# State-space mixer, MLP, gated recurrence and MLP over 512 tokens

A Trainium2 kernel in Tile, and a series of changes to it. Each change is traced through the code, then its result is given.

The kernel runs a state-space layer, an MLP with an embedding gate, a gated recurrence and a second MLP with a gate on 512 tokens, held in `acc` as four chunks of 128. Most weights arrive by DMA in `raw` tiles, ScalarE and VectorE split each into a high and a low F32R part, and `mm3` adds three products of those parts in a PSUM bank. The MLP's second matrix product uses seven block products: `half_blocks` and `weight_sums` form the sums and `block_product` issues the products. Tiles come from tagged pools with fixed slot counts, and the tile framework makes every wait from the reads and writes of each tile. The order of TensorE is left to the scheduler, except inside `manual_schedule`, where TensorE keeps the order of the code.

## The inputs

The reference program's inputs, by name, type and shape:

~~~text
x: float32 [1, 512, 1024]
p: float32 [2, 1, 512, 256]
ssd_w_in: float32 [1, 1024, 5152]
ssd_conv_w: float32 [1, 4, 3072]
ssd_conv_b: float32 [1, 3072]
ssd_dt_bias: float32 [1, 32]
ssd_a_log: float32 [1, 32]
ssd_d: float32 [1, 32]
ssd_norm_w: float32 [1, 2048]
ssd_w_out: float32 [1, 2048, 1024]
hgrn_w_in: float32 [1, 1024, 4096]
hgrn_lower_bounds: float32 [1, 1024]
hgrn_norm_w: float32 [1, 128]
hgrn_w_out: float32 [1, 1024, 1024]
ln_g: float32 [2, 2, 1024]
ln_b: float32 [2, 2, 1024]
mlp_w1: float32 [2, 1024, 4096]
mlp_w2: float32 [2, 4096, 1024]
ple_w_proj: float32 [2, 256, 1024]
ple_w_gate: float32 [2, 1024, 1024]
~~~

## The kernel

This version passes the check below. Parts that the changes do not touch are left out, as marked.

~~~python
from contextlib import ExitStack
import numpy as np
import concourse.bass as bass
from concourse import mybir
from concourse._compat import with_exitstack
F32 = mybir.dt.float32
F32R = mybir.dt.float32r
U8 = mybir.dt.uint8
AF = mybir.ActivationFunctionType
ALU = mybir.AluOpType
PSUM = bass.MemoryType.PSUM
P = 128
T = 512
NCH = 4
D = 1024
DI = 2048
NG = 4
FF = 4096
PLE = 256
ALPHA = 4.0 ** 0.25
EPS = 1e-5
LEAD = 100
RAWS = 3
FIRST = 1000
SOON = 40
TURN = 200
PERIODS = ("TTTTTTTT",) + 3 * ("TTQTQTQTQTQTQTQ",) + ("QQQQQQQ",)
SUMS = (150, 300, 300, 300)
JOBS = "q0 q1 v0 q2 q3 g0 q4 q5 v1 q6 q7 g1 o".split()
LEADIN = 6.0
GAPS = (6.0, 12.0, 9.0, 9.0), (11.0, 10.0, 10.0, 10.0), (12.0, 11.0, 11.0, 11.0), (10.0, 9.0, 5.0, 4.0), (4.0, 4.0, 5.0, 0.0)
CONSTS = dict(ident=P, triu=P, eps=1, convw=96, convb=24, dskip=16, snw=16, dtc=2, hlb=8, hnw=1)
@with_exitstack
def trunk(ctx: ExitStack, tc, a):
    nc = tc.nc
    pool = lambda name, bufs, **kw: ctx.enter_context(tc.tile_pool(name=name, bufs=bufs, **kw))
    cpool = pool("consts", 1)
    raws = pool("raws", RAWS)
    whip = pool("whip", 6)
    wlop = pool("wlop", 6)
    b8 = pool("b8", 9)
    accp = pool("accp", 1)
    w4 = pool("w4", 2)
    sm = pool("sm", 2)
    pad = pool("pad", 1)
    psj = pool("psj", 4, space=PSUM)
    pst = pool("pst", 1, space=PSUM)
    psy = pool("psy", 1, space=PSUM)
    psm = pool("psm", 1, space=PSUM)
    uid = [0]
    def nm(s):
        uid[0] += 1
        return f"{s}_{uid[0]}"
    def mk(p, shape, tag, dt=F32, **kw):
        return p.tile(list(shape), dt, tag=tag, name=nm(tag), **kw)
    def f32(t):
        return t.bitcast(F32)
    two = dict(cv=2, cm=2, cbm=2, pv=2)
    mlp = dict(r=8, blk=2, sg=2)
    bufs = dict(ssd=dict(two, xs=3, sz=3, btok=2, xdt=2, xw=2, ecs=2, ss=2), mlp0=mlp, hgrn=dict(qx=2, f=2, k=4, qo=2, qt=4, xc=2, gg=2, tot=4, sc=2, scd=2, btok=2), mlp1=mlp)
    phase = []
    def begin(name):
        if phase:
            phase[1].__exit__(None, None, None)
            phase.clear()
        phase.append(tc.tile_pool(name=name, bufs=1, reuse_waits="tile"))
        phase.append(phase[0].__enter__())
        phase.reverse()
        phase.append(bufs[name])
    def tmp(tag, shape, dt=F32):
        return mk(phase[0], shape, tag, dt, bufs=phase[2].get(tag, 1))
    def bank(p, tag):
        return mk(p, [P, T], tag)
    def bc(ap, axis, n):
        v = ap.unsqueeze(axis)
        shape = list(v.shape)
        shape[axis] = n
        return v.to_broadcast(shape)
    def unit(src, lead=LEAD):
        n = src.shape[1]
        with tc.high_priority(offset=lead):
            raw = mk(raws, [P, 1024], "raw")
            nc.sync.dma_start(raw[:, :n], src)
        return split(raw[:, :n], lead)
    def split(f, lead=LEAD):
        n = f.shape[1]
        with tc.high_priority(offset=lead):
            hi = mk(whip, [P, 1024], "whi", F32R)
            nc.scalar.copy(hi[:, :n], f)
            lo = mk(wlop, [P, 1024], "wlo", F32R)
            nc.vector.tensor_sub(lo[:, :n], f, f32(hi[:, :n]))
        return hi, lo
    def mm3(out, sh, sl, mh, ml, start, stop, **kw):
        nc.tensor.matmul(out, sh, mh, start=start, stop=False, **kw)
        nc.tensor.matmul(out, sh, ml, start=False, stop=False, **kw)
        nc.tensor.matmul(out, sl, mh, start=False, stop=stop, **kw)
    class Split:
        def __init__(self, n):
            self.hi = [mk(b8, [P, 4, T], "b8", F32R) for _ in range((n + 3) // 4)]
            self.lo = [mk(b8, [P, 4, T], "b8", F32R) for _ in range((n + 3) // 4)]
        def h(self, k, sl=slice(0, T)):
            return self.hi[k // 4][:, k % 4, sl]
        def l(self, k, sl=slice(0, T)):
            return self.lo[k // 4][:, k % 4, sl]
    def project(src, xs, ps, m=P, tok=slice(0, T)):
        hi, lo = src
        for k in range(8):
            c = slice(k * m, (k + 1) * m)
            mm3(ps[:m, tok], hi[:, c], lo[:, c], xs.h(k, tok), xs.l(k, tok), k == 0, k == 7)
    nc.gpsimd.memset(mk(pad, [P, 16], "pad"), 0.0)
    begin("ssd")
    acc = mk(accp, [P, NCH, D], "acc")
    zero = tmp("y", [P, P])
    with tc.high_priority(offset=FIRST + 100):
        nc.vector.memset(zero, 0.0)
        rest = bank(psm, "pm")
        for i in range(8):
            nc.tensor.matmul(rest[:, 0:P], zero, zero, start=True, stop=True)
    x_s = Split(8)
    early = [(mk(whip, [P, 4, 256], "whi", F32R), mk(wlop, [P, 4, 256], "wlo", F32R)) for _ in range(2)]
    with tc.high_priority(offset=FIRST):
# ... lines 122 to 152 left out
    def ln_params(i):
        g = mk(w4, [P, D], "a")
        b = mk(w4, [P, D], "b")
        nc.sync.dma_start(g, a["ln"][2 * i : 2 * i + 1, :].to_broadcast([P, D]))
        nc.sync.dma_start(b, a["ln"][2 * i + 1 : 2 * i + 2, :].to_broadcast([P, D]))
        return g, b
# ... lines 159 to 182 left out
    def transpose_split(src, dst, c):
# ... lines 184 to 189 left out
        for q, pt in enumerate(pts):
            v = pt.rearrange("p (j t) -> p j t", j=4)
            h = dst.hi[q][:, :, sl]
            with tc.high_priority(offset=TURN):
                nc.scalar.copy(h, v)
                nc.vector.tensor_sub(dst.lo[q][:, :, sl], v, f32(h))
    def out_part(units, n, xs, c, h, first, scale, last=False, sums=None):
        sl = slice(c * P, (c + 1) * P)
        ps = bank(psj, "pj")
# ... lines 199 to 203 left out
        with tc.high_priority(offset=SOON if last else 0):
# ... lines 205 to 210 left out
            else:
                nc.vector.tensor_add(d, ps, d)
    def out_project(w, xs, first, after=None, turned=None, sums=None, scale=None):
        if after is not None:
            units = [unit(w[i]) for i in range(4)]
            for c in range(NCH):
                for h in range(2):
                    out_part(units[2 * h : 2 * h + 2], 4, xs, c, h, first, scale, True, sums)
                after(c)
                turned(c)
        else:
            for h in range(2):
                units = [unit(w[2 * h + i]) for i in range(2)]
                for c in range(NCH):
                    out_part(units, 4, xs, c, h, first, scale)
    def norm(i, junk=lambda: tmp("sg", [P, T])):
        gb = ln_params(i)
        h_s = Split(8)
        sums = mk(sm, [P, NCH, 2], "lnsum") if i else None
        def chunk(c):
            with tc.high_priority(offset=SOON if c < 2 or i % 2 == 0 else 0):
                layer_norm(c, gb, sums, junk)
        return h_s, chunk, lambda c: transpose_split(acc[:, c, :], h_s, c), sums
    def half_blocks(blk, z0, z1, p):
        ks = slice(2 * p, 2 * p + 2)
        a11, a12, a21, a22 = z0[:, :, 256:], z1[:, :, 256:], z0[:, :, :256], z1[:, :, :256]
        def put(name, f):
            hi, lo = blk[name][:, 0, ks, :], blk[name][:, 1, ks, :]
            nc.scalar.copy(hi, f)
            nc.vector.tensor_sub(lo, f, f32(hi))
        put("a11", a11)
        put("a22", a22)
        nc.vector.tensor_add(a22, a21, a22)
        put("a12", a12)
        nc.vector.tensor_sub(a21, a11, a21)
        nc.vector.tensor_sub(a11, a22, a11)
        nc.vector.tensor_sub(a12, a12, a11)
        put("s2", a11)
        put("s3", a21)
        put("s1", a22)
        put("s4", a12)
    def weight_sums(w, lead):
        t = [[None, None] for _ in range(4)]
        def load(i, u, src):
            t[i][u] = tmp("r", [P, 1024])
            nc.sync.dma_start(t[i][u], src)
        with tc.high_priority(offset=lead):
            for u in range(2):
                load(0, u, w[0][1][u])
# ... lines 260 to 267 left out
        return t
    def block_product(w, blk, lead, first, after=None, turns=None, sums=None):
        t1, t2, t3, t4 = weight_sums(w, lead)
        seen = set() if first else {(i, j) for i in range(2) for j in range(2)}
        banks = {}
        def product(x, f, name, start, i, j, turns=None):
            us = [split(v) if f in (t1, t2, t3, t4) else unit(v) for v in f]
            if start:
                banks[name] = [bank(psy, "py%d" % c) if name == "x" else bank(psj, "pj") for c in range(2)]
            t = blk[x]
            for c in range(2):
                ps = banks[name][c]
                sl = slice(c * P, (c + 1) * P)
                for k in range(4):
                    hi, lo = us[k // 2]
                    ks = slice((k % 2) * 512, (k % 2 + 1) * 512)
                    w_ = hi[:, ks], lo[:, ks]
                    mm3(ps, t[:, 0, k, sl], t[:, 1, k, sl], *w_, start and k == 0, k == 3, skip_group_check=True)
                    if turns and (c, k) == (0, 3):
                        turns()
                d = acc[:, 2 - 2 * i + c, j * 512 : (j + 1) * 512]
                with tc.high_priority(offset=SOON if after else 0):
                    if after and f in (w[1][0], t1, t4, w[1][1]):
                        nc.vector.tensor_tensor_reduce(
                            d, ps, d, 1.0, 0.0, ALU.add, ALU.add, sums[:, 2 - 2 * i + c, j : j + 1]
                        )
                    elif (i, j) in seen:
                        nc.vector.tensor_add(d, ps, d)
                    else:
                        nc.vector.scalar_tensor_tensor(d, d, ALPHA, ps, ALU.mult, ALU.add)
            seen.add((i, j))
        p1 = lambda: product("a11", w[0][0], "x", True, 0, 0)
        p2 = lambda: product("a12", w[1][0], "z", True, 0, 0)
        p6 = lambda: product("s2", t2, "x", False, 1, 0)
        p7 = lambda: product("s3", t3, "y", True, 1, 1)
        p5 = lambda: product("s1", t1, "x", False, 1, 1)
        p4 = lambda: product("a22", t4, "y", False, 1, 0)
        p3 = lambda: product("s4", w[1][1], "x", False, 0, 1, turns)
        for f in (p1, p7, p6, p4, p5, p2, p3) if after else (p1, p2, p6, p7, p5, p4, p3):
            f()
            if after and f is p5:
                after(0), after(1)
            if after and f is p3:
                after(2), after(3)
            yield
    def mlp_and_gate(layer, h_s, last):
        w1, w2 = a[f"w1_{layer}"], a[f"w2_{layer}"]
        blocks = {}
        def hidden(g):
            names = ("a11", "a12", "a22", "s1", "s2", "s3", "s4")
            blocks[g] = {
                n: tmp("blk", [P, 2, 4, 256], F32R) if n in ("s3", "s4") else mk(b8, [P, 2, 4, 256], "b8", F32R)
                for n in names
            }
            for p in range(2):
                tiles = [4 * (2 * g + r) + 2 * p + i for r in range(2) for i in range(2)]
                us = []
                if g == p == 0:
                    for m in tiles:
                        us.append((unit(w1[m]), bank(psj, "pj")))
                        project(us[-1][0], h_s, us[-1][1], tok=slice(0, 256))
                zs = []
                for r in range(2):
                    z = mk(w4, [P, 2, T], "ab"[r])
                    for i in range(2):
                        if us:
                            u, ps = us[2 * r + i]
                            project(u, h_s, ps, tok=slice(256, 512))
                        else:
                            ps = bank(psj, "pj")
                            project(unit(w1[tiles[2 * r + i]]), h_s, ps)
                        nc.scalar.activation(z[:, i], ps, AF.Relu)
                        if i == 1:
                            nc.scalar.activation(z, z, AF.Square)
                            zs.append(z)
                            if r == 1:
                                half_blocks(blocks[g], *zs, p)
                        yield
        for g, period in enumerate(PERIODS):
            if g < 4:
                tiles = hidden(g)
            if g > 0:
                if g == 4:
                    h_s, after, turned, sums = norm(2 * layer + 1)
                    p_s = (mk(w4, [P, 2, T], "a", F32R), mk(w4, [P, 2, T], "b", F32R))
                    praw = mk(raws, [P, 1024], "raw")
                    nc.sync.dma_start(praw, a[f"pT_{layer}"].rearrange("p k t -> p (k t)"))
                    praw = praw.rearrange("p (k t) -> p k t", k=2)
                    nc.scalar.copy(p_s[0], praw)
                    nc.vector.tensor_sub(p_s[1], praw, f32(p_s[0]))
                w = [[[w2[8 * g - 8 + 4 * i + 2 * j + u] for u in range(2)] for j in range(2)] for i in range(2)]
                products = block_product(w, blocks.pop(g - 1), SUMS[g - 1], g == 1, *((after, lambda: turned(0), sums) if g == 4 else ()))
            for op in period:
                next(tiles if op == "T" else products)
        x_n = None if last else Split(8)
        late = []
        def turn(h, c):
            sl = slice(c * P, (c + 1) * P)
            pt = bank(pst, "pt")
            for j in range(4):
                nc.tensor.transpose(pt[:, j * P : (j + 1) * P], acc[:, c, h * 512 + j * P : h * 512 + (j + 1) * P], ident)
            v = pt.rearrange("p (j t) -> p j t", j=4)
            hh = x_n.hi[h][:, :, sl]
            nc.scalar.copy(hh, v)
            nc.vector.tensor_sub(x_n.lo[h][:, :, sl], v, f32(hh))
        pps = {}
        def proj(c, pu):
            pp = pps[c] = bank(*((psj, "pj") if c > 1 and pps else (psy, "py%d" % (c % 2))))
            for k in range(2):
                ks = slice(k * 512, (k + 1) * 512)
                mm3(pp, p_s[0][:, k, c * P : (c + 1) * P], p_s[1][:, k, c * P : (c + 1) * P], pu[0][:, ks], pu[1][:, ks], k == 0, k == 1)
        for h in range(2):
            pu = unit(a[f"wp_{layer}"][h])
            gu = [unit(a[f"wg_{layer}"][4 * h + j]) for j in range(4)]
            for c in range(NCH):
                sl = slice(c * P, (c + 1) * P)
                if h == c == 0:
                    for i in range(NCH):
                        proj(i, pu)
                        if i == 1:
                            turned(1)
                if h == 1:
                    proj(c, pu)
                pp = pps.pop(c)
                pg = bank(psj, "pj")
                sg = tmp("sg", [P, T])
                parts = 2 if last and h == 1 and c == NCH - 1 else 1
                for i in range(parts):
                    n = 512 // parts
                    if i:
                        pg = bank(psj, "pj")
                    cs = slice(i * n, (i + 1) * n)
                    for k in range(8):
                        ks = slice((k % 2) * 512 + i * n, (k % 2) * 512 + (i + 1) * n)
                        mh, ml = gu[k // 2][0][:, ks], gu[k // 2][1][:, ks]
                        mm3(pg[:, cs], h_s.h(k, sl), h_s.l(k, sl), mh, ml, k == 0, k == 7)
                        if h == 0 and c < 2 and k == 2:
                            turned(c + 2)
                    nc.scalar.activation(sg[:, cs], pg[:, cs], AF.Sigmoid)
                    nc.vector.tensor_mul(sg[:, cs], pp[:, cs], sg[:, cs])
                    fs = slice(h * 512 + i * n, h * 512 + (i + 1) * n)
                    d = acc[:, c, fs]
                    nc.vector.tensor_add(d, sg[:, cs], d)
                    if last:
                        nc.sync.dma_start(a["out"][c * P : (c + 1) * P, fs], d)
                while late:
                    late.pop(0)()
                if not last:
                    late.append(lambda h=h, c=c: turn(h, c))
        return x_n, late
    ps = bank(psj, "pj")
    first = [bank(psy, "py0"), bank(psy, "py1")]
    for k in range(8):
        if k == 6:
            for i in range(8):
                for c in range(NCH):
                    nc.tensor.matmul(
                        ps[32 * c : 32 * c + 32, 0:P],
                        dtw[:, 32 * i : 32 * i + 32],
                        slots[i][:, c * P : (c + 1) * P],
                        start=i == 0,
                        stop=i == 7,
                        skip_group_check=True,
                    )
        parts = [tuple(v[:, k % 4, i * P : (i + 1) * P] for v in early[k // 4]) for i in range(2)]
        if k == 0:
            for out, (hi, lo) in zip(first, parts):
                nc.tensor.matmul(out, hi, x_s.h(0), start=True, stop=False)
            for out, (hi, lo) in zip(first, parts):
                nc.tensor.matmul(out, lo, x_s.h(0), start=False, stop=False)
            for out, (hi, lo) in zip(first, parts):
                nc.tensor.matmul(out, hi, x_s.l(0), start=False, stop=False)
        else:
            for out, (hi, lo) in zip(first, parts):
                mm3(out, hi, lo, x_s.h(k), x_s.l(k), False, k == 7)
    row = lambda tag: tmp(tag, [P, P])
    dtb, alog = dtc[:, 0:1], dtc[:, 1:2]
    pre = ps[:, 0:P]
    ab = row("xs")
    nc.scalar.activation(ab, pre, AF.Abs, bias=dtb)
    nc.scalar.activation(ab, ab, AF.Exp, scale=-1.0)
    vb = row("sz")
    nc.vector.tensor_scalar(vb, pre, dtb, 0.0, ALU.add, ALU.max)
    up = row("cv")
    nc.vector.tensor_scalar_add(up, ab, 1.0)
    r1 = row("cbm")
    nc.vector.scalar_tensor_tensor(r1, up, -1.0, ab, ALU.add, ALU.subtract)
    ru = row("cbm")
    nc.vector.reciprocal(ru, up)
    nc.vector.tensor_mul(r1, r1, ru)
    nc.scalar.activation(up, up, AF.Ln)
    nc.vector.tensor_sub(up, up, r1)
    dt = row("xdt")
    nc.vector.tensor_add(dt, vb, up)
    ea = mk(cpool, [P, 1], "ea")
    nc.scalar.activation(ea, alog, AF.Exp)
    da = row("xs")
    nc.vector.tensor_scalar(da, dt, ea, -1.0, ALU.mult, ALU.mult)
    cs = row("y")
    nc.vector.tensor_tensor_scan(cs, ones_l, da, 0.0, ALU.mult, ALU.add)
    csd = a["csd"]
# ... lines 469 to 473 left out
    def dt_tail():
        pt = bank(psm, "pm")
        for i, src in enumerate((dt, wt, cs)):
            nc.tensor.transpose(pt[:, i * P : (i + 1) * P], src, ident)
        t = mk(cpool, [P, 3, NCH, 32], "toks")
        nc.vector.tensor_copy(t, pt[:, : 3 * P].rearrange("p (i c h) -> p i c h", i=3, c=NCH))
        return [t[:, i] for i in range(3)]
    def conv_silu(ps, i, out):
        cv = tmp("cv", [P, T])
        nc.scalar.activation(cv, ps, AF.Identity, scale=convw[:, i, 3:4], bias=convb[:, i : i + 1])
        for k in range(3):
            d = 3 - k
            nc.vector.scalar_tensor_tensor(cv[:, d:], ps[:, : T - d], convw[:, i, k : k + 1], cv[:, d:], ALU.mult, ALU.add)
        nc.scalar.activation(out, cv, AF.Silu)
    wssd = a["wssd"]
    def projected(i):
        if i < 2:
            return first[i]
        ps = bank(psj, "pj")
        project(unit(wssd[i - 2]), x_s, ps)
        return ps
    def bc_group(g):
        bcm = []
        for which in range(2):
            ps = projected(10 * g + which)
            t = tmp(("bm", "cm")[which], [P, T])
            conv_silu(ps, 16 + 4 * which + g, t)
            bcm.append(t)
        return bcm
# ... lines 503 to 519 left out
    def x_part(j):
        ps = projected(10 * (j // 4) + 2 + 2 * (j % 4))
        xs = tmp("xs", [P, T])
        conv_silu(ps, j, xs)
        live[j] = [xs]
    def z_part(j):
        ps = projected(10 * (j // 4) + 3 + 2 * (j % 4))
        sz = tmp("sz", [P, T])
        nc.scalar.activation(sz, ps, AF.Silu)
        live[j].append(sz)
    def load_decay(j):
        csb = mk(w4, [P, 2, T], "a")
        nc.sync.dma_start(csb, bass.AP(tensor=csd.tensor, offset=csd.offset + 2 * j * T, ap=[[0, P], [T, 2], [1, T]]))
        decay[j] = csb
    def turn_x(j, pt):
        dt_tok, w_tok, cs_tok = toks
        xs = live[j][0]
        for c in range(NCH):
            nc.tensor.transpose(pt[:, c * P : (c + 1) * P], xs[:, c * P : (c + 1) * P], ident)
        hs = slice(2 * j, 2 * j + 2)
        ptv = pt.rearrange("p (c h q) -> p c h q", c=NCH, h=2)
        xw = tmp("xw", [P, 3, 2, 64])
        nc.vector.tensor_mul(xw, ptv[:, 0:3], bc(w_tok[:, 0:3, hs], 3, 64))
        xdt = tmp("xdt", [P, NCH, 2, 64])
        nc.vector.tensor_mul(xdt, ptv, bc(dt_tok[:, :, hs], 3, 64))
        live[j] += [xw, xdt]
    def decays(j):
# ... lines 547 to 552 left out
        for r in range(2):
            for c in range(NCH):
# ... lines 555 to 557 left out
                )
        ecs = tmp("ecs", [P, 2, 3 * P])
        nc.scalar.activation(ecs, csb[:, :, P:], AF.Exp)
        nc.scalar.activation(m, m, AF.Exp)
        nc.vector.tensor_mul(m, m, bc(cbm, 1, 2))
        nc.vector.tensor_mul(ecs, ecs, bc(cm[:, P:], 1, 2))
        live[j] += [cd, m, ecs]
    def states(j):
        xs, sz, xw, xdt, cd, m, ecs = live[j]
        btok = prep[j // 4][0]
        pst_ = bank(psm, "pm")
        for c in range(3):
            nc.tensor.matmul(
                pst_[:, c * P : (c + 1) * P], btok[:, c, :], xw[:, c].rearrange("p h q -> p (h q)"), start=True, stop=True
            )
        pv = tmp("pv", [P, 3, 2, 64])
        stv = pst_[:, : 3 * P].rearrange("p (c h q) -> p c h q", c=3, h=2)
        with tc.high_priority(offset=LEAD + SOON):
            nc.vector.tensor_copy(pv[:, 0], stv[:, 0])
            for c in range(1, 3):
                nc.vector.tensor_mul(pv[:, c], pv[:, c - 1], bc(cd[:, :, c], 2, 64))
                nc.vector.tensor_add(pv[:, c], stv[:, c], pv[:, c])
        live[j].append(pv)
    def mixed(j):
        xs, sz, xw, xdt, cd, m, ecs, pv = live.pop(j)
        yd = bank(psy, "py%d" % (j % 2))
        for c in range(NCH):
            sl = slice(c * P, (c + 1) * P)
            for r in range(2):
                nc.tensor.matmul(yd[64 * r : 64 * r + 64, sl], xdt[:, c, r, :], m[:, r, sl], start=True, stop=c == 0)
            for r in range(2 if c else 0):
                nc.tensor.matmul(
                    yd[64 * r : 64 * r + 64, sl],
                    pv[:, c - 1, r, :],
                    ecs[:, r, (c - 1) * P : c * P],
                    start=False,
                    stop=True,
                )
        return yd, xs, sz
    ys, ss = {}, {}
    def finish(j, yd, xs, sz):
        g, i = j // 4, j % 4
        if i == 0:
            ys[g] = Split(4)
        y = tmp("y", [P, T])
        nc.vector.scalar_tensor_tensor(y, xs, dskip[:, j : j + 1], yd, ALU.mult, ALU.add)
        nc.vector.tensor_mul(y, y, sz)
        w = snw[:, j : j + 1]
        nc.scalar.activation(ys[g].h(i), y, AF.Copy, scale=w)
        nc.vector.scalar_tensor_tensor(ys[g].l(i), y, w, f32(ys[g].h(i)), ALU.mult, ALU.subtract)
        sq = tmp("ss" if i == 0 else "sq", [P, T])
        nc.scalar.activation(sq, y, AF.Square)
        if i == 0:
            ss[g] = sq
        else:
            nc.vector.tensor_add(ss[g], ss[g], sq)
    def rms_group(g, pr):
        for c in range(NCH):
            for r in range(0, P, 64):
                nc.tensor.matmul(
                    pr[r : r + 64, 64 * c : 64 * c + 64], ss[g][:, c * P + r : c * P + r + 64], ones_s, start=True, stop=True
                )
        ri = mk(sm, [P, NCH], "ri")
        nc.scalar.activation(ri, pr[:, : 64 * NCH].rearrange("p (c n) -> p c n", c=NCH)[:, :, 0], AF.Sqrt, bias=eps)
        nc.vector.reciprocal(ri, ri)
        return ri
    def pieces(g, ri):
        for h in range(2):
            units = [unit(a["wso"][4 * g + 2 * h + i]) for i in range(2)]
            for c in range(NCH):
                out_part(units, 4, ys[g], c, h, False, ri)
                yield
    outs = iter(())
    bcm = {}
    with tc.manual_schedule(engines={mybir.EngineType.PE}):
        for j in range(17):
            if j < 16:
                load_decay(j)
                if j % 4 == 0:
                    bcm[j // 4] = bc_group(j // 4)
# ... lines 638 to 641 left out
            if j == 4:
                nc.sync.dma_start(acc, a["x"])
                for c in range(NCH):
                    nc.vector.tensor_scalar(acc[:, c, :], acc[:, c, :], ALPHA, None, ALU.mult)
            if j == 1:
                z_part(1)
                prep[0] = bc_prep(bcm[0], bank(pst, "pt"), "py0")
                toks.extend(dt_tail())
                turn_x(0, bank(psy, "py1"))
                decays(0)
                continue
# ... lines 653 to 662 left out
            if j == 16:
                next(outs), next(outs)
            states(j - 1)
            done = mixed(j - 2)
            if j % 4 == 2 and j > 2:
                outs = pieces(j // 4 - 1, rms_group(j // 4 - 1, bank(psy, "py1")))
            finish(j - 2, *done)
            if j < 16:
                z_part(j)
                if j % 4 == 0:
                    prep[j // 4] = bc_prep(bcm[j // 4], bank(psm, "pm"), "py1")
                turn_x(j, bank(pst, "pt"))
                decays(j)
                next(outs, None), next(outs, None)
        next(outs)
        finish(15, *mixed(15))
        next(outs)
        for _ in outs:
            pass
    h_s, *after = norm(0)
    out_project(a["wso"][12:16], ys[3], False, *after, scale=rms_group(3, bank(psm, "pm")))
    begin("mlp0")
    x_s, late = mlp_and_gate(0, h_s, False)
    begin("hgrn")
    maskf = tmp("mf", [P, 32])
    nc.sync.dma_start(maskf, a["masks"][:, 0:32])
    masks = tmp("mu", [P, 112], U8)
    raw_masks = tmp("tot", [P, 256])
    nc.sync.dma_start(raw_masks[:, 0:112], a["masks"][:, 32:])
    nc.vector.tensor_copy(masks, raw_masks[:, 0:112])
    full = [tmp("sc", [P, NCH, P]) for _ in range(2)]
    for t in full:
        nc.gpsimd.memset(t, 0.0)
    lb0 = mk(cpool, [P, 8], "lb0")
    nc.vector.tensor_sub(lb0, hlb, hlb)
    nc.scalar.activation(lb0, lb0, AF.Exp)
    lbr = mk(cpool, [P, 8], "lbr")
    nc.vector.reciprocal(lbr, lb0)
    nc.vector.tensor_mul(lb0, lb0, lbr)
    lb = mk(cpool, [P, 8], "lb")
    nc.vector.tensor_sub(lb, lb0, lb0)
    lbc = mk(cpool, [P, 8], "lbc")
    nc.vector.tensor_scalar(lbc, lb, -1.0, 1.0, ALU.mult, ALU.add)
    def gated(i, which, by_chunk=False):
        name = "vg"[which]
        pair = [mk(w4, [P, NCH, 256], "ab"[which]) for _ in range(2 - i)]
        if i:
            if which == 0:
                made["last"] = mk(b8, [P, 2, NCH, 256], "b8")
            pair.append(made["last"][:, which])
        ps = {}
        def part(c, j, un):
            if j == 0:
                ps[c] = bank(psj, "pj")
            sl = slice(c * P, (c + 1) * P)
            for k in range(2):
                hi, lo = (v[:, k * 512 : (k + 1) * 512] for v in un)
                mm3(ps[c], x_s.h(2 * j + k, sl), x_s.l(2 * j + k, sl), hi, lo, j == k == 0, j == 3 and k == 1)
                yield 0.68
            if j == 3:
                for t, half in zip(pair, (0, 256)):
                    nc.scalar.activation(t[:, c, :], ps[c][:, half : half + 256], AF.Silu if which else AF.Copy)
        source = lambda j: unit(a["whvg"][8 * i + 4 * which + j])
        if by_chunk:
            units = [source(j) for j in range(4)]
# ... lines 728 to 736 left out
    def qf(h):
        ps = []
        for w in range(2):
            hi, lo = unit(a["whq"][2 * h + w])
            ps.append(bank(psj, "pj"))
            for k in range(8):
                c = slice(k * P, (k + 1) * P)
                mm3(ps[w], hi[:, c], lo[:, c], x_s.h(k), x_s.l(k), k == 0, k == 7)
                yield 0.68
            if w == 0:
# ... lines 747 to 770 left out
    def background():
        values = gated(0, 0, True)
        for _ in range(8):
            yield next(values)
        for f in late:
            f()
        for job in JOBS:
            i = int(job[1:] or 0)
            if job == "v0":
                yield from values
                continue
            yield from out0() if job == "o" else qf(i) if job[0] == "q" else gated(i, "vg".index(job[0]))
# ... lines 783 to 785 left out
    def need(*key):
        while key not in made:
            next(bg)
        return made[key]
    def fill(n):
        credit[0] += n
        while credit[0] > 0:
            n = next(bg, None)
            if n is None:
                return
            credit[0] -= n
    vec = nc.vector
    R = range(2)
# ... lines 799 to 810 left out
        def blocks(ps, base, n, moving):
            for r in R:
                for c in range(NCH):
                    for b in range(4):
                        ts = slice(128 * c + 32 * b, 128 * c + 32 * b + 32)
                        nc.tensor.matmul(
                            ps[r][32 * b : 32 * b + 32, base + n * c : base + n * c + n],
                            kk[r][:, ts],
                            moving(r, 4 * c + b),
                            start=True,
                            stop=True,
                        )
        def choose(view, at, psv):
            n = view.shape[3]
            m = masks[:, at : at + 8 * n].rearrange("p (g a b) -> p g a b", g=2, a=n)
            vec.copy_predicated(view, bc(m, 1, NCH), psv)
# ... lines 827 to 939 left out
    def tail(n):
# ... lines 941 to 957 left out
        for r in R:
# ... lines 959 to 963 left out
            for c in range(1, 3):
                vec.scalar_tensor_tensor(
                    sv[r][:, c], sv[r][:, c - 1], tot[r][:, c : c + 1], pss[r][:, c * P : (c + 1) * P], ALU.mult, ALU.add
                )
        yield
        po = spare()
        o = [tmp("qo", [P, 32, 28]).rearrange("p a b -> p (a b)")[:, :T].rearrange("p (c v) -> p c v", c=NCH) for r in R]
        for r in R:
            vs = slice(r * P, (r + 1) * P)
            for c in range(NCH):
                sl = slice(c * P, (c + 1) * P)
                nc.tensor.matmul(po[r][:, sl], full[r][:, c, :], v[:, c, vs], start=True, stop=c == 0)
                if c:
                    nc.tensor.matmul(po[r][:, sl], qt[r][:, sl], sv[r][:, c - 1, :], start=False, stop=True)
        ms = mk(sm, [P, 2, NCH], "hms")
        for r in R:
            for c in range(NCH):
                nc.scalar.activation(
                    o[r][:, c, :], po[r][:, c * P : (c + 1) * P], AF.Square, accum_out=ms[:, r, c : c + 1]
                )
        nc.scalar.activation(ms, ms, AF.Sqrt, scale=1.0 / P, bias=eps)
        ri = mk(sm, [P, 2, NCH], "hri")
        vec.reciprocal(ri, ms)
        for r in R:
            vs = slice(r * P, (r + 1) * P)
            for c in range(NCH):
                vec.scalar_tensor_tensor(
                    o[r][:, c, :], po[r][:, c * P : (c + 1) * P], ri[:, r, c : c + 1], sg[:, c, vs], ALU.mult, ALU.mult
                )
        yield
        pt = spare()
        for r in R:
            i = (2 * n + r) % 4
            for c in range(NCH):
                nc.tensor.transpose(pt[r][:, c * P : (c + 1) * P], o[r][:, c, :], ident)
            nc.scalar.activation(s.h(i), pt[r], AF.Copy, scale=hnw[:, 0:1])
            vec.scalar_tensor_tensor(s.l(i), pt[r], hnw[:, 0:1], f32(s.h(i)), ALU.mult, ALU.subtract)
        yield
    halves = []
    with tc.manual_schedule(engines={mybir.EngineType.PE}):
        need("q", 1)
        old = iter(())
        for n, gaps in enumerate(GAPS):
            new = iter(())
            if n < 4:
                if n % 2 == 0:
                    halves.append(Split(4))
                new = scores(n)
                next(new)
            if n == 0:
                fill(LEADIN)
            for i, amount in enumerate(gaps):
                next(old, None)
                next(new, None)
                fill(amount)
            old = tail(n) if n < 4 else None
        for _ in bg:
            pass
    h_s, *after = norm(2, lambda: tmp("qo", [P, 32, 28]).rearrange("p a b -> p (a b)")[:, :T])
    out_project(a["who"][4:8], halves[1], False, *after)
    begin("mlp1")
    mlp_and_gate(1, h_s, True)
    phase[1].__exit__(None, None, None)
def _masks():
    s = np.arange(P)[:, None] % 32
    n, j, r = np.unravel_index(np.arange(32), (2, 4, 4))
    by_r = np.lexsort((j, r, n)).reshape(2, 16)
    out = [s == l for l in by_r]
    for back in range(1, 4):
        for l in by_r:
            l = l[4 * back :]
            out.append(s == l - back)
    for back in range(1, 4):
        for g in range(2):
            l = 16 * g + np.arange(4 * back, 16)
            out.append(s // 4 == l // 4 - back)
    out.append((s < 16) & (np.arange(16) >= 0))
    return np.concatenate(out, axis=1).astype(np.float32)
def _tiles_m(w):
    k, m = w.shape
    return np.ascontiguousarray(w.reshape(k // P, P, m // P, P).transpose(2, 1, 0, 3)).reshape(m // P, P, k)
def _tiles_g(w):
    k = w.shape[0]
    v = w.reshape(k // 512, 2, 2, P, 2, 512).transpose(0, 4, 1, 3, 2, 5)
    return np.ascontiguousarray(v).reshape(k // 128, P, D)
def _tiles_h(w):
    k = w.shape[0]
    v = w.reshape(k // 256, 2, P, 2, 512).transpose(3, 0, 2, 1, 4)
    return np.ascontiguousarray(v).reshape(k // 128, P, D)
def _cols(v):
    return np.ascontiguousarray(v.reshape(-1, P).T)
def _rows(v):
    return np.ascontiguousarray(v.reshape(-1, P, v.shape[1]).transpose(1, 0, 2))
def kernel(**inputs):
# ... lines 1058 to 1076 left out
    dtc = np.tile(np.stack([g["ssd_dt_bias"][0], g["ssd_a_log"][0]], axis=1), (4, 1))
# ... lines 1078 to 1090 left out
    arrays = {
        "x": np.ascontiguousarray(x.reshape(NCH, P, D).transpose(1, 0, 2)),
        "xw": early.transpose(1, 0, 2),
        "wdt": np.ascontiguousarray(wdt.reshape(8, P, 32).transpose(1, 0, 2)).reshape(P, 256),
        "wssd": np.stack(order[2:]),
        "wso": _tiles_g(g["ssd_w_out"][0]),
        "whq": np.stack([t[h] for h in range(8) for t in (tq, tf)]),
        "whvg": np.concatenate([_tiles_h(t)[4 * i : 4 * i + 4] for i in range(2) for t in (hv, hg)]),
        "who": _tiles_g(g["hgrn_w_out"][0]),
        "cst": np.concatenate([consts[n] for n in CONSTS], axis=1),
        "masks": _masks(),
        "ln": np.stack([v[i] for i in range(4) for v in (lng, lnb)]),
    }
    for i in range(2):
        arrays[f"w1_{i}"] = _tiles_m(g["mlp_w1"][i])
        arrays[f"w2_{i}"] = _tiles_g(g["mlp_w2"][i])
        arrays[f"wp_{i}"] = _tiles_h(g["ple_w_proj"][i])
        arrays[f"wg_{i}"] = _tiles_h(g["ple_w_gate"][i])
        arrays[f"pT_{i}"] = _rows(g["p"][i, 0].T)
    nc = _bacc.Bacc("TRN2", target_bir_lowering=False, num_devices=1, dynamic_dma_scratch_size=1024)
    feeds, args = {}, {}
    for name, v in arrays.items():
        v = np.ascontiguousarray(v)
        feeds[f"in_{name}"] = v
        args[name] = nc.dram_tensor(f"in_{name}", v.shape, mybir.dt.from_np(v.dtype), kind="ExternalInput").ap()
    args["csd"] = nc.dram_tensor("csd", (32, T), F32).ap()
    args["out"] = nc.dram_tensor("out_0", (T, D), F32, kind="ExternalOutput").ap()
    with _tile.TileContext(nc) as tc:
        trunk(tc, args)
    r = _run(nc, [feeds], core_ids=[0])
    return r.results[0]["out_0"].reshape(1, T, D)
~~~

## The check

Each version is built for the chip and then run in the instruction-level simulator with its race detector on. The run must end, and the outputs must be finite and agree with the reference within bounds. A version can fail by a data race (a PSUM bank conflict among them), a semaphore race, a deadlock, NaN or inf, wrong values, a read of memory that it has not written, or a refusal by the build. The simulator fills memory that was never written with NaN and refuses most reads of bytes that still belong to an earlier tile. Tile gives a tile its slot at its first write; tiles of one tag take their slots in the order in which the code first writes them, while other ready work may be reordered; a deadlock over slots is found when the kernel is built.

## Change 1, to the kernel above

This one passes the check and is taken as given; a later change starts from it.

~~~diff
--- before.py
+++ after.py
@@ -310,6 +310,25 @@
             if after and f is p3:
                 after(2), after(3)
             yield
+    def embed(layer):
+        with tc.high_priority(offset=2 * LEAD):
+            p_s = (mk(w4, [P, 2, T], "a", F32R), mk(w4, [P, 2, T], "b", F32R))
+            praw = mk(raws, [P, 1024], "raw")
+            nc.sync.dma_start(praw, a[f"pT_{layer}"].rearrange("p k t -> p (k t)"))
+            praw = praw.rearrange("p (k t) -> p k t", k=2)
+            nc.scalar.copy(p_s[0], praw)
+            nc.vector.tensor_sub(p_s[1], praw, f32(p_s[0]))
+        for h in range(2):
+            pu = unit(a[f"wp_{layer}"][h], 2 * LEAD)
+            out = tmp("blk", [P, NCH, T])
+            for c in range(NCH):
+                pp = bank(psj, "pj")
+                for k in range(2):
+                    ks = slice(k * 512, (k + 1) * 512)
+                    cs = slice(c * P, (c + 1) * P)
+                    mm3(pp, p_s[0][:, k, cs], p_s[1][:, k, cs], pu[0][:, ks], pu[1][:, ks], k == 0, k == 1)
+                nc.scalar.copy(out[:, c], pp)
+            nc.sync.dma_start(a["ple"][layer, h], out.rearrange("p c t -> p (c t)"))
     def mlp_and_gate(layer, h_s, last):
         w1, w2 = a[f"w1_{layer}"], a[f"w2_{layer}"]
         blocks = {}
~~~

## Change 2, on top of change 1

~~~diff
--- before.py
+++ after.py
@@ -332,6 +332,7 @@
     def mlp_and_gate(layer, h_s, last):
         w1, w2 = a[f"w1_{layer}"], a[f"w2_{layer}"]
         blocks = {}
+        embed(layer)
         def hidden(g):
             names = ("a11", "a12", "a22", "s1", "s2", "s3", "s4")
             blocks[g] = {
@@ -349,8 +350,8 @@
                 for r in range(2):
                     z = mk(w4, [P, 2, T], "ab"[r])
                     for i in range(2):
-                        if us:
-                            u, ps = us[2 * r + i]
+                        if us and r == 0:
+                            u, ps = us[i]
                             project(u, h_s, ps, tok=slice(256, 512))
                         else:
                             ps = bank(psj, "pj")
@@ -368,12 +369,6 @@
             if g > 0:
                 if g == 4:
                     h_s, after, turned, sums = norm(2 * layer + 1)
-                    p_s = (mk(w4, [P, 2, T], "a", F32R), mk(w4, [P, 2, T], "b", F32R))
-                    praw = mk(raws, [P, 1024], "raw")
-                    nc.sync.dma_start(praw, a[f"pT_{layer}"].rearrange("p k t -> p (k t)"))
-                    praw = praw.rearrange("p (k t) -> p k t", k=2)
-                    nc.scalar.copy(p_s[0], praw)
-                    nc.vector.tensor_sub(p_s[1], praw, f32(p_s[0]))
                 w = [[[w2[8 * g - 8 + 4 * i + 2 * j + u] for u in range(2)] for j in range(2)] for i in range(2)]
                 products = block_product(w, blocks.pop(g - 1), SUMS[g - 1], g == 1, *((after, lambda: turned(0), sums) if g == 4 else ()))
             for op in period:
@@ -389,25 +384,14 @@
             hh = x_n.hi[h][:, :, sl]
             nc.scalar.copy(hh, v)
             nc.vector.tensor_sub(x_n.lo[h][:, :, sl], v, f32(hh))
-        pps = {}
-        def proj(c, pu):
-            pp = pps[c] = bank(*((psj, "pj") if c > 1 and pps else (psy, "py%d" % (c % 2))))
-            for k in range(2):
-                ks = slice(k * 512, (k + 1) * 512)
-                mm3(pp, p_s[0][:, k, c * P : (c + 1) * P], p_s[1][:, k, c * P : (c + 1) * P], pu[0][:, ks], pu[1][:, ks], k == 0, k == 1)
+        pp = []
+        for c in range(NCH):
+            pp.append(tmp("r", [P, 2, T]))
+            nc.sync.dma_start(pp[c], a["ple"][layer, :, :, c * T : (c + 1) * T].rearrange("h p t -> p h t"))
         for h in range(2):
-            pu = unit(a[f"wp_{layer}"][h])
             gu = [unit(a[f"wg_{layer}"][4 * h + j]) for j in range(4)]
             for c in range(NCH):
                 sl = slice(c * P, (c + 1) * P)
-                if h == c == 0:
-                    for i in range(NCH):
-                        proj(i, pu)
-                        if i == 1:
-                            turned(1)
-                if h == 1:
-                    proj(c, pu)
-                pp = pps.pop(c)
                 pg = bank(psj, "pj")
                 sg = tmp("sg", [P, T])
                 parts = 2 if last and h == 1 and c == NCH - 1 else 1
@@ -420,10 +404,10 @@
                         ks = slice((k % 2) * 512 + i * n, (k % 2) * 512 + (i + 1) * n)
                         mh, ml = gu[k // 2][0][:, ks], gu[k // 2][1][:, ks]
                         mm3(pg[:, cs], h_s.h(k, sl), h_s.l(k, sl), mh, ml, k == 0, k == 7)
-                        if h == 0 and c < 2 and k == 2:
-                            turned(c + 2)
+                        if h == 0 and c < 3 and k == 4:
+                            turned(c + 1)
                     nc.scalar.activation(sg[:, cs], pg[:, cs], AF.Sigmoid)
-                    nc.vector.tensor_mul(sg[:, cs], pp[:, cs], sg[:, cs])
+                    nc.vector.tensor_mul(sg[:, cs], pp[c][:, h, cs], sg[:, cs])
                     fs = slice(h * 512 + i * n, h * 512 + (i + 1) * n)
                     d = acc[:, c, fs]
                     nc.vector.tensor_add(d, sg[:, cs], d)
@@ -1132,6 +1116,7 @@
         v = np.ascontiguousarray(v)
         feeds[f"in_{name}"] = v
         args[name] = nc.dram_tensor(f"in_{name}", v.shape, mybir.dt.from_np(v.dtype), kind="ExternalInput").ap()
+    args["ple"] = nc.dram_tensor("ple", (2, 2, P, NCH * T), F32).ap()
     args["csd"] = nc.dram_tensor("csd", (32, T), F32).ap()
     args["out"] = nc.dram_tensor("out_0", (T, D), F32, kind="ExternalOutput").ap()
     with _tile.TileContext(nc) as tc:
~~~

The change calls `embed` at the start of `mlp_and_gate`, reloads its result from `ple` into `pp` before the gate, and limits use of the prefetched `us` to `r == 0`. Two things are to be checked: whether `psj` banks in `us` that no later instruction reads are freed for later tiles, and whether each `pp[c]` load follows and matches the stores to `ple`.

`psj` has four banks. `embed` uses eight in turn, and `nc.scalar.copy(out[:, c], pp)` reads each one in the same pass. The prefetch then fills four entries of `us`, each by 8 × 3 matmuls over `tok=slice(0, 256)`. With `if us and r == 0`, only `us[0]` and `us[1]` are used again. The other two banks have those 24 matmuls as their only accesses, so each slot returns once they are done. The `else` branch takes a fresh bank for `r == 1` and projects all 512 tokens into it.

`embed` stores `out` to `ple[layer, h]` for both `h`, 128 × 2048 values each, with chunk `c` at columns `c * T`. The `pp[c]` load comes after the `g` loop and reads those columns as `h p t -> p h t`, so `pp[c][:, h]` is half `h` of chunk `c`. The Trainium skill's DMA page says that only a completion semaphore orders two such DMAs; the framework makes that wait from the read after the write.

`turned(c + 1)` runs inside chunk `c`, ahead of chunk `c + 1`'s matmuls.

Verdict: it passes the check.

Result: the version passed the check.

## Change 3, to the kernel above

~~~diff
--- before.py
+++ after.py
@@ -613,10 +613,7 @@
             nc.vector.tensor_add(ss[g], ss[g], sq)
     def rms_group(g, pr):
         for c in range(NCH):
-            for r in range(0, P, 64):
-                nc.tensor.matmul(
-                    pr[r : r + 64, 64 * c : 64 * c + 64], ss[g][:, c * P + r : c * P + r + 64], ones_s, start=True, stop=True
-                )
+            nc.tensor.matmul(pr[:, 64 * c : 64 * c + 64], ss[g][:, c * P : (c + 1) * P], ones_s, start=True, stop=True)
         ri = mk(sm, [P, NCH], "ri")
         nc.scalar.activation(ri, pr[:, : 64 * NCH].rearrange("p (c n) -> p c n", c=NCH)[:, :, 0], AF.Sqrt, bias=eps)
         nc.vector.reciprocal(ri, ri)
~~~

The change replaces the two 64-partition matmuls per chunk in `rms_group` with one matmul over all 128 partitions. Two things are to be checked: whether each token's sum reaches the same partition and columns of `pr` as before, and whether the columns of earlier chunks keep their values when a later matmul with `start=True` writes the same bank.

The stationary operand is now `ss[g][:, c * P : (c + 1) * P]`, 128 channels by 128 tokens, and output partition `m` receives the channel sum of token `c * P + m`, weighted by `ones_s`. In the old pair, the matmul at `r` put token `c * P + r + m` on partition `r + m`, for `r` 0 and 64. Both forms cover partitions 0 to 127 with the same tokens, and both write columns `64 * c` to `64 * c + 63` with `ones_s` as the moving operand.

The four matmuls share one bank and use 256 of its 512 columns. Each has `start=True`. The Trainium skill's PSUM page says that such a matmul clears the written-bits of the whole bank over the quadrants it writes, while bytes it does not write keep their data. Every column group is written by exactly one matmul and nothing accumulates onto it later, so a cleared bit changes no value. The `AF.Sqrt` activation reads column `64 * c` of each group after all four matmuls, through its dependency on `pr`, and finds four valid sums per partition.

Verdict: it passes the check.

Result: the version passed the check.

## Change 4, on top of change 2

~~~diff
--- before.py
+++ after.py
@@ -24,7 +24,7 @@
 FIRST = 1000
 SOON = 40
 TURN = 200
-PERIODS = ("TTTTTTTT",) + 3 * ("TTQTQTQTQTQTQTQ",) + ("QQQQQQQ",)
+PERIODS = ("TTTTTTT",) + 3 * ("TTQTQTQTQTQTQTQ",) + ("QQQQQQQ",)
 SUMS = (150, 300, 300, 300)
 JOBS = "q0 q1 v0 q2 q3 g0 q4 q5 v1 q6 q7 g1 o".split()
 LEADIN = 6.0
@@ -310,7 +310,7 @@
             if after and f is p3:
                 after(2), after(3)
             yield
-    def embed(layer):
+    def embed(layer, turned):
         with tc.high_priority(offset=2 * LEAD):
             p_s = (mk(w4, [P, 2, T], "a", F32R), mk(w4, [P, 2, T], "b", F32R))
             praw = mk(raws, [P, 1024], "raw")
@@ -329,10 +329,11 @@
                     mm3(pp, p_s[0][:, k, cs], p_s[1][:, k, cs], pu[0][:, ks], pu[1][:, ks], k == 0, k == 1)
                 nc.scalar.copy(out[:, c], pp)
             nc.sync.dma_start(a["ple"][layer, h], out.rearrange("p c t -> p (c t)"))
-    def mlp_and_gate(layer, h_s, last):
+            if h == 0:
+                turned(2)
+    def mlp_and_gate(layer, h_s, last, turned):
         w1, w2 = a[f"w1_{layer}"], a[f"w2_{layer}"]
         blocks = {}
-        embed(layer)
         def hidden(g):
             names = ("a11", "a12", "a22", "s1", "s2", "s3", "s4")
             blocks[g] = {
@@ -343,9 +344,11 @@
                 tiles = [4 * (2 * g + r) + 2 * p + i for r in range(2) for i in range(2)]
                 us = []
                 if g == p == 0:
-                    for m in tiles:
+                    for m in tiles[:2]:
                         us.append((unit(w1[m]), bank(psj, "pj")))
                         project(us[-1][0], h_s, us[-1][1], tok=slice(0, 256))
+                        if len(us) == 1:
+                            early_turned(3)
                 zs = []
                 for r in range(2):
                     z = mk(w4, [P, 2, T], "ab"[r])
@@ -363,8 +366,13 @@
                             if r == 1:
                                 half_blocks(blocks[g], *zs, p)
                         yield
+        early_turned = turned
+        tiles = hidden(0)
+        with tc.manual_schedule(engines={mybir.EngineType.PE}):
+            embed(layer, turned)
+            next(tiles)
         for g, period in enumerate(PERIODS):
-            if g < 4:
+            if 0 < g < 4:
                 tiles = hidden(g)
             if g > 0:
                 if g == 4:
@@ -683,9 +691,10 @@
         for _ in outs:
             pass
     h_s, *after = norm(0)
-    out_project(a["wso"][12:16], ys[3], False, *after, scale=rms_group(3, bank(psm, "pm")))
+    with tc.manual_schedule(engines={mybir.EngineType.PE}):
+        out_project(a["wso"][12:16], ys[3], False, *after, scale=rms_group(3, bank(psm, "pm")))
     begin("mlp0")
-    x_s, late = mlp_and_gate(0, h_s, False)
+    x_s, late = mlp_and_gate(0, h_s, False, after[1])
     begin("hgrn")
     maskf = tmp("mf", [P, 32])
     nc.sync.dma_start(maskf, a["masks"][:, 0:32])
@@ -1023,9 +1032,10 @@
         for _ in bg:
             pass
     h_s, *after = norm(2, lambda: tmp("qo", [P, 32, 28]).rearrange("p a b -> p (a b)")[:, :T])
-    out_project(a["who"][4:8], halves[1], False, *after)
+    with tc.manual_schedule(engines={mybir.EngineType.PE}):
+        out_project(a["who"][4:8], halves[1], False, *after)
     begin("mlp1")
-    mlp_and_gate(1, h_s, True)
+    mlp_and_gate(1, h_s, True, after[1])
     phase[1].__exit__(None, None, None)
 def _masks():
     s = np.arange(P)[:, None] % 32
~~~

The change puts `out_project`, `embed` and the first hidden step under manual PE order, prefetches two hidden tiles, and passes `turned` in for calls on chunks 2 and 3. Two things are to be checked: whether repeating `turned` on those chunks leaves `h_s` right for every reader, and whether the fixed PE order lets every `psj` and transpose bank be freed before its next writer.

`out_project` calls `turned(c)` for all four chunks; `embed` repeats chunk 2, and the first hidden step repeats chunk 3 through `early_turned(3)`. Each call turns `acc[:, c, :]` into that chunk's columns of `h_s`. The products that update `acc` begin with the first `Q` at `g == 1`, so the repeats write the values already there. The one projection ahead of `early_turned(3)` has `tok=slice(0, 256)`, columns of chunks 0 and 1. The projections over `slice(256, 512)` follow both repeats and wait for their copies.

In code order `embed` has one live `psj` bank, read by `nc.scalar.copy(out[:, c], pp)`, and `us` has two, against four slots. `transpose_split` reads its banks by `nc.scalar.copy(h, v)` and `tensor_sub` in the same call. `out_part` likewise reads its own `psj` bank in the same call. None of those readers waits for a TensorE instruction that stands later, so every bank is freed by work that stands before its next writer.

One early `next(tiles)` plus seven `T` steps makes eight, the number of yields in `hidden(0)`.

Verdict: it passes the check.

Result: the version passed the check.

## Change 5, to the kernel above

~~~diff
--- before.py
+++ after.py
@@ -55,9 +55,9 @@
         return p.tile(list(shape), dt, tag=tag, name=nm(tag), **kw)
     def f32(t):
         return t.bitcast(F32)
-    two = dict(cv=2, cm=2, cbm=2, pv=2)
+    two = dict(cv=2, cm=2)
     mlp = dict(r=8, blk=2, sg=2)
-    bufs = dict(ssd=dict(two, xs=3, sz=3, btok=2, xdt=2, xw=2, ecs=2, ss=2), mlp0=mlp, hgrn=dict(qx=2, f=2, k=4, qo=2, qt=4, xc=2, gg=2, tot=4, sc=2, scd=2, btok=2), mlp1=mlp)
+    bufs = dict(ssd=dict(two, xs=4, sz=4, xdt=2, ecs=2, ss=2), mlp0=mlp, hgrn=dict(qx=2, f=2, k=4, qo=2, qt=4, xc=2, gg=2, tot=4, sc=2, scd=2, btok=2), mlp1=mlp)
     phase = []
     def begin(name):
         if phase:
~~~

The change alters the `ssd` pool's buffer counts: `cbm`, `pv`, `btok` and `xw` go from two to one, while `xs` and `sz` go from three to four. Two things are to be checked: whether `pv` of one step is released by `mixed` without waiting on the next step's `pv`, and whether `r1` and `ru`, both tagged `cbm`, can get the slots their lifetimes need.

With one `pv` slot, `states(j - 1)` comes to write its `pv` with `tensor_copy(pv[:, 0], stv[:, 0])` while the `pv` of `j - 2` is still held. The call `mixed(j - 2)` follows, and its matmuls read the `pv`, `ecs`, `xdt` and `m` of step `j - 2`. On TensorE they stand behind the three matmuls of `states(j - 1)`, which read `btok` and `xw` and write a PSUM bank. Neither group needs the new `pv`, so `mixed` can release the old one.

The tag `cbm` is no longer in the `ssd` counts, so `phase[2].get(tag, 1)` gives it one slot. `r1 = row("cbm")` takes that slot when `scalar_tensor_tensor(r1, up, ...)` writes it. `ru = row("cbm")` needs a slot for `reciprocal(ru, up)`: one held, none free. `r1` is released only after its last reader, `tensor_sub(up, up, r1)`. That reader needs the result of `tensor_mul(r1, r1, ru)`, which needs `ru` written.

So `ru` waits for `r1`, and `r1` waits for `ru`. No reordering breaks this circle, and the build finds it.

Verdict: it deadlocks.

Result: the version deadlocked.

~~~text
DeadlockException: Deadlock detected!
Tile cbm_28_263 (needed by I-264, InstReciprocal from kernel.py::456) is waiting for a slot of tag 'cbm' of pool 'ssd' (bufs=1); all of that tag's slots are held by cbm_27_261.
Tile cv_56_406 (needed by I-407, InstActivation from kernel.py::483) is waiting for a slot of tag 'cv' of pool 'ssd' (bufs=2); all of that tag's slots are held by cv_26_259, cv_44_333.
Tile whi_145_868 (needed by I-869, InstTensorCopy from kernel.py::89) is waiting for a slot of tag 'whi' of pool 'whip' (bufs=6); all of that tag's slots are held by whi_110_661, whi_121_732, whi_133_792, whi_139_830, whi_77_494, whi_91_567.
Tile raw_182_1086 (needed by I-1087, InstDMACopy from kernel.py::83) is waiting for a slot of tag 'raw' of pool 'raws' (bufs=3); all of that tag's slots are held by raw_144_866, raw_155_942, raw_171_1015.
[cut]
~~~
